# Scatter-matrix construction relative to the token split and the overflow table in the expert-pair pipeline

A Trainium2 kernel in Tile, reviewed for correctness before it was run.

## The reference

~~~python
import math
import jax, jax.numpy as jnp
from jax import lax
import numpy as np
D_MODEL = 1024
BATCH = 1
SEQ = 512
DEPTH = 1
HEAD_DIM = 64
N_MOBA_HEADS = 6
N_SB_HEADS = 6
N_MEM_HEADS = 4
MOBA_WIDTH = N_MOBA_HEADS * HEAD_DIM
SB_WIDTH = N_SB_HEADS * HEAD_DIM
MEM_WIDTH = N_MEM_HEADS * HEAD_DIM
N_MEM = 256
MOBA_BLOCK = 256
MOBA_TOPK = 3
MOBA_QCHUNK = 64
SB_QBLOCK = 128
N_BUCKETS = 32
MAX_DISTANCE = 128
N_GROUPS = 4
EXPERTS_PER_GROUP = 8
N_EXPERTS = N_GROUPS * EXPERTS_PER_GROUP
EXPERT_TOPK = 2
D_EXPERT = 512
MOE_BLOCK = 256
N_BRANCH = 3
PROJ_WIDTH = 3 * MOBA_WIDTH + 3 * SB_WIDTH + MEM_WIDTH + N_BRANCH * D_MODEL
DEEPNORM_ALPHA = (2.0 * DEPTH) ** 0.25
DEEPNORM_BETA = (8.0 * DEPTH) ** -0.25
LN_EPS = 1e-5
NEG = -1e30
kernel_name = "hybrid_moba_stickbreak_memxattn_hiermoe_deepnorm"
def layer_norm(x, g, b):
    xf = x.astype(jnp.float32)
    mu = xf.mean(-1, keepdims=True)
    var = jnp.square(xf - mu).mean(-1, keepdims=True)
    return ((xf - mu) * lax.rsqrt(var + LN_EPS) * g + b).astype(x.dtype)
def t5_bucket(rel):
    rel = jnp.maximum(rel, 0)
    max_exact = N_BUCKETS // 2
    rel_f = jnp.maximum(rel, 1).astype(jnp.float32)
    large = max_exact + (jnp.log(rel_f / max_exact) / math.log(MAX_DISTANCE / max_exact)
                         * (N_BUCKETS - max_exact)).astype(jnp.int32)
    large = jnp.minimum(large, N_BUCKETS - 1)
    return jnp.where(rel < max_exact, rel, large)
def split_heads(t, n_heads):
    B, S, _ = t.shape
    return t.reshape(B, S, n_heads, HEAD_DIM).transpose(0, 2, 1, 3)
def merge_heads(t):
    B, H, S, dh = t.shape
    return t.transpose(0, 2, 1, 3).reshape(B, S, H * dh)
def moba_attention(q, k, v, rel_bias):
    B, H, S, dh = q.shape
    dtype = q.dtype
    q, k, v = (t.astype(jnp.float32) for t in (q, k, v))
    scale = dh ** -0.5
    nb = -(-S // MOBA_BLOCK)
    pad = nb * MOBA_BLOCK - S
    k = jnp.pad(k, ((0, 0), (0, 0), (0, pad), (0, 0)))
    v = jnp.pad(v, ((0, 0), (0, 0), (0, pad), (0, 0)))
    kb = k.reshape(B, H, nb, MOBA_BLOCK, dh)
    vb = v.reshape(B, H, nb, MOBA_BLOCK, dh)
    k_mean = kb.mean(axis=3)
    topk = min(MOBA_TOPK, nb - 1)
    bias_ht = rel_bias.T.astype(jnp.float32)
    blk_ar = jnp.arange(MOBA_BLOCK)
    b_idx = jnp.arange(B)[:, None, None]
    h_idx = jnp.arange(H)[None, :, None]
    h_idx4 = jnp.arange(H)[None, :, None, None]
    def partial_attn(s, vals, eq):
        m = s.max(-1)
        p = jnp.exp(s - m[..., None])
        return m, p.sum(-1), jnp.einsum(eq, p, vals)
    def chunk(args):
        c, qc = args
        start = c * MOBA_QCHUNK
        q_pos = start + jnp.arange(MOBA_QCHUNK)
        own = start // MOBA_BLOCK
        k_own = lax.dynamic_index_in_dim(kb, own, axis=2, keepdims=False)
        v_own = lax.dynamic_index_in_dim(vb, own, axis=2, keepdims=False)
        rel = q_pos[:, None] - (own * MOBA_BLOCK + blk_ar)[None, :]
        s = jnp.einsum('bhqd,bhkd->bhqk', qc, k_own) * scale + bias_ht[:, t5_bucket(rel)][None]
        s = jnp.where(rel >= 0, s, NEG)
        stats = [partial_attn(s, v_own, 'bhqk,bhkd->bhqd')]
        if topk > 0:
            gate = jnp.einsum('bhqd,bhnd->bhqn', qc, k_mean)
            gate = jnp.where(jnp.arange(nb) < own, gate, NEG)
            _, sel = lax.top_k(gate, topk)
            for r in range(topk):
                idx = sel[..., r]
                k_sel = kb[b_idx, h_idx, idx]
                v_sel = vb[b_idx, h_idx, idx]
                rel = q_pos[:, None] - (idx[..., None] * MOBA_BLOCK + blk_ar)
                s = (jnp.einsum('bhqd,bhqkd->bhqk', qc, k_sel) * scale
                     + bias_ht[h_idx4, t5_bucket(rel)])
                s = jnp.where(r < own, s, NEG)
                stats.append(partial_attn(s, v_sel, 'bhqk,bhqkd->bhqd'))
        m = jnp.stack([st[0] for st in stats])
        l = jnp.stack([st[1] for st in stats])
        o = jnp.stack([st[2] for st in stats])
        w = jnp.exp(m - m.max(0))
        return (w[..., None] * o).sum(0) / (w * l).sum(0)[..., None]
    nc = S // MOBA_QCHUNK
    qcs = q.reshape(B, H, nc, MOBA_QCHUNK, dh).transpose(2, 0, 1, 3, 4)
    out = lax.map(chunk, (jnp.arange(nc), qcs))
    return out.transpose(1, 2, 0, 3, 4).reshape(B, H, S, dh).astype(dtype)
def stick_breaking_attention(q, k, v):
    B, H, S, dh = q.shape
    dtype = q.dtype
    scale = dh ** -0.5
    kf = k.astype(jnp.float32)
    vf = v.astype(jnp.float32)
    nqb = S // SB_QBLOCK
    qbs = q.astype(jnp.float32).reshape(B, H, nqb, SB_QBLOCK, dh).transpose(2, 0, 1, 3, 4)
    k_pos = jnp.arange(S)
    def block(args):
        i, qb = args
        q_pos = i * SB_QBLOCK + jnp.arange(SB_QBLOCK)
        strict = k_pos[None, :] < q_pos[:, None]
        z = jnp.einsum('bhqd,bhkd->bhqk', qb, kf) * scale
        log_keep = jnp.where(strict, jax.nn.log_sigmoid(-z), 0.0)
        log_stick = lax.cumsum(log_keep, axis=3, reverse=True) - log_keep
        a = jnp.where(strict, jnp.exp(jax.nn.log_sigmoid(z) + log_stick), 0.0)
        return jnp.einsum('bhqk,bhkd->bhqd', a, vf)
    out = lax.map(block, (jnp.arange(nqb), qbs))
    return out.transpose(1, 2, 0, 3, 4).reshape(B, H, S, dh).astype(dtype)
def memory_attention(q, k, v):
    scale = q.shape[-1] ** -0.5
    s = jnp.einsum('bhqd,bhmd->bhqm', q.astype(jnp.float32), k.astype(jnp.float32)) * scale
    p = jax.nn.softmax(s, axis=-1)
    return jnp.einsum('bhqm,bhmd->bhqd', p, v.astype(jnp.float32)).astype(q.dtype)
def hybrid_mixer(x, mem, w_in, w_mem_kv, rel_bias, w_br_moba, w_br_sb, w_br_mem, w_out):
    sizes = (MOBA_WIDTH, MOBA_WIDTH, MOBA_WIDTH, SB_WIDTH, SB_WIDTH, SB_WIDTH, MEM_WIDTH)
    offsets = []
    acc = 0
    for sz in sizes:
        acc += sz
        offsets.append(acc)
    proj = x @ w_in
    q_a, k_a, v_a, q_b, k_b, v_b, q_m, gate_logits = jnp.split(proj, offsets, axis=-1)
    y_a = merge_heads(moba_attention(split_heads(q_a, N_MOBA_HEADS), split_heads(k_a, N_MOBA_HEADS),
                                     split_heads(v_a, N_MOBA_HEADS), rel_bias))
    y_b = merge_heads(stick_breaking_attention(split_heads(q_b, N_SB_HEADS), split_heads(k_b, N_SB_HEADS),
                                               split_heads(v_b, N_SB_HEADS)))
    k_m, v_m = jnp.split(mem @ w_mem_kv, 2, axis=-1)
    y_m = merge_heads(memory_attention(split_heads(q_m, N_MEM_HEADS), split_heads(k_m, N_MEM_HEADS),
                                       split_heads(v_m, N_MEM_HEADS)))
    B, S, _ = x.shape
    gates = jax.nn.sigmoid(gate_logits.reshape(B, S, N_BRANCH, D_MODEL))
    merged = (gates[:, :, 0] * (y_a @ w_br_moba)
              + gates[:, :, 1] * (y_b @ w_br_sb)
              + gates[:, :, 2] * (y_m @ w_br_mem))
    return merged @ w_out
def hierarchical_moe(x, w_router_group, b_router_group, w_router_expert, b_router_expert,
                     w_gate, w_up, w_down):
    B, S, D = x.shape
    xt = x.reshape(-1, D)
    N = xt.shape[0]
    g_prob = jax.nn.softmax((xt @ w_router_group + b_router_group).astype(jnp.float32), axis=-1)
    g_p, g_idx = lax.top_k(g_prob, 1)
    e_logits = (xt @ w_router_expert + b_router_expert).astype(jnp.float32)
    e_logits = e_logits.reshape(N, N_GROUPS, EXPERTS_PER_GROUP)
    e_in_group = jnp.take_along_axis(e_logits, g_idx[:, :, None], axis=1)[:, 0]
    top_l, top_i = lax.top_k(e_in_group, EXPERT_TOPK)
    gate = g_p * jax.nn.softmax(top_l, axis=-1)
    expert = g_idx * EXPERTS_PER_GROUP + top_i
    M = N * EXPERT_TOPK
    flat_e = expert.reshape(M)
    flat_tok = jnp.arange(M) // EXPERT_TOPK
    flat_gate = gate.reshape(M)
    order = jnp.argsort(flat_e)
    e_sorted = flat_e[order]
    tok_sorted = flat_tok[order]
    gate_sorted = flat_gate[order]
    counts = jnp.bincount(flat_e, length=N_EXPERTS)
    padded = (counts + MOE_BLOCK - 1) // MOE_BLOCK * MOE_BLOCK
    start = jnp.cumsum(counts) - counts
    pstart = jnp.cumsum(padded) - padded
    dest = pstart[e_sorted] + (jnp.arange(M) - start[e_sorted])
    n_blocks = -(-M // MOE_BLOCK) + N_EXPERTS
    P = n_blocks * MOE_BLOCK
    x_pad = jnp.zeros((P, D), xt.dtype).at[dest].set(xt[tok_sorted])
    block_expert = jnp.clip(jnp.searchsorted(pstart + padded, jnp.arange(n_blocks) * MOE_BLOCK, side='right'),
                            0, N_EXPERTS - 1)
    def expert_block(args):
        xb, e = args
        h = jax.nn.silu(xb @ w_gate[e]) * (xb @ w_up[e])
        return h @ w_down[e]
    y_pad = lax.map(expert_block, (x_pad.reshape(n_blocks, MOE_BLOCK, D), block_expert)).reshape(P, D)
    y_assign = y_pad[dest] * gate_sorted[:, None].astype(y_pad.dtype)
    out = jax.ops.segment_sum(y_assign, tok_sorted, num_segments=N)
    return out.reshape(B, S, D)
def setup_inputs(seed: int = 0) -> dict:
    key = jax.random.key(seed)
    ks = jax.random.split(key, 20)
    f32 = jnp.float32
    L, D = DEPTH, D_MODEL
    def nrm(k, shape, scale):
        return jax.random.normal(k, shape, f32) * scale
    return {
        "x": nrm(ks[0], (BATCH, SEQ, D), 1.0),
        "mem": nrm(ks[1], (BATCH, N_MEM, D), 1.0),
        "w_in": nrm(ks[2], (L, D, PROJ_WIDTH), D ** -0.5),
        "w_mem_kv": nrm(ks[3], (L, D, 2 * MEM_WIDTH), D ** -0.5),
        "rel_bias": nrm(ks[4], (N_BUCKETS, N_MOBA_HEADS), 0.5),
        "w_br_moba": nrm(ks[5], (L, MOBA_WIDTH, D), MOBA_WIDTH ** -0.5),
        "w_br_sb": nrm(ks[6], (L, SB_WIDTH, D), SB_WIDTH ** -0.5),
        "w_br_mem": nrm(ks[7], (L, MEM_WIDTH, D), MEM_WIDTH ** -0.5),
        "w_out": nrm(ks[8], (L, D, D), D ** -0.5 * DEEPNORM_BETA),
        "ln1_g": 1.0 + nrm(ks[9], (L, D), 0.02),
        "ln1_b": nrm(ks[10], (L, D), 0.02),
        "w_router_group": nrm(ks[11], (L, D, N_GROUPS), D ** -0.5),
        "b_router_group": nrm(ks[12], (L, N_GROUPS), 0.01),
        "w_router_expert": nrm(ks[13], (L, D, N_EXPERTS), D ** -0.5),
        "b_router_expert": nrm(ks[14], (L, N_EXPERTS), 0.01),
        "w_gate": nrm(ks[15], (L, N_EXPERTS, D, D_EXPERT), D ** -0.5),
        "w_up": nrm(ks[16], (L, N_EXPERTS, D, D_EXPERT), D ** -0.5),
        "w_down": nrm(ks[17], (L, N_EXPERTS, D_EXPERT, D), D_EXPERT ** -0.5 * DEEPNORM_BETA),
        "ln2_g": 1.0 + nrm(ks[18], (L, D), 0.02),
        "ln2_b": nrm(ks[19], (L, D), 0.02),
    }
def reference(x, mem, w_in, w_mem_kv, rel_bias, w_br_moba, w_br_sb, w_br_mem, w_out, ln1_g, ln1_b,
              w_router_group, b_router_group, w_router_expert, b_router_expert,
              w_gate, w_up, w_down, ln2_g, ln2_b):
    for l in range(DEPTH):
        mix = hybrid_mixer(x, mem, w_in[l], w_mem_kv[l], rel_bias, w_br_moba[l], w_br_sb[l],
                           w_br_mem[l], w_out[l])
        x = layer_norm(DEEPNORM_ALPHA * x + mix, ln1_g[l], ln1_b[l])
        ffn = hierarchical_moe(x, w_router_group[l], b_router_group[l], w_router_expert[l],
                               b_router_expert[l], w_gate[l], w_up[l], w_down[l])
        x = layer_norm(DEEPNORM_ALPHA * x + ffn, ln2_g[l], ln2_b[l])
    return x
_drawn_inputs = setup_inputs
def setup_inputs(seed=0):
    import zlib
    import numpy as np
    out = dict(_drawn_inputs(seed))
    spreads = {}
    factors = {'b_router_group': 7.592, 'b_router_expert': 7.561, 'ln2_g': 2.913, 'ln2_b': 2.842}
    for name, (base, spread) in spreads.items():
        noise = np.random.default_rng([zlib.crc32(name.encode()), seed]).standard_normal(out[name].shape)
        drawn = base * np.exp(spread * noise) if base else spread * noise
        out[name] = __import__('jax').numpy.asarray(drawn.astype(out[name].dtype))
    for name, factor in factors.items():
        out[name] = (out[name] * factor).astype(out[name].dtype)
    return out
~~~

## The kernel before

This version deadlocked:

~~~text
DeadlockException: Deadlock detected!
Tile sel_4923 (needed by I-4925, InstTensorScalarPtr from kernel.py::633) is waiting for a slot of tag 'sel' (without tag= or offset=, a tile's tag is its name) of pool 'slots' (bufs=2); all of that tag's slots are held by sel_4373, sel_4667.
Tile r3_4329 (needed by I-4331, InstTensorTensor from kernel.py::699) is waiting for a slot of tag 'sT' of pool 'late' (bufs=1); all of that tag's slots are held by sT_4299.
Tile cb_4437 (needed by I-4438, InstMatmult from kernel.py::685) is waiting for a slot of tag 'cb' (without tag= or offset=, a tile's tag is its name) of pool 'ps2' (bufs=2); all of that tag's slots are held by cb_4400, cb_4404.
Tile r4_4934 (needed by I-4935, InstDMACopy from kernel.py::461) is waiting for a slot of tag 'r4' (without tag= or offset=, a tile's tag is its name) of pool 'ring4' (bufs=2); all of that tag's slots are held by r4_4176, r4_4911.
Tile r2_4937 (needed by I-4938, InstDMACopy from kernel.py::461) is waiting for a slot of tag 'r2' (without tag= or offset=, a tile's tag is its name) of pool 'ring2' (bufs=4); all of that tag's slots are held by r2_4582, r2_4597, r2_4599, r2_4678.
Tile r1_4978 (needed by I-4979, InstDMACopy from kernel.py::461) is waiting for a slot of tag 'r1' (without tag= or offset=, a tile's tag is its name) of pool 'ring1' (bufs=6); all of that tag's slots are held by r1_4681, r1_4690, r1_4693, r1_4719, r1_4722, r1_4731.
[cut]
~~~

Parts that the change does not touch are left out, as marked.

~~~python
import math
from contextlib import ExitStack
import numpy as np
import concourse.bass as bass
import concourse.tile as tile
from concourse import mybir
from concourse._compat import with_exitstack
from concourse.masks import make_identity
F32 = mybir.dt.float32
F32R = mybir.dt.float32r
BF16 = mybir.dt.bfloat16
I32 = mybir.dt.int32
U32 = mybir.dt.uint32
AF = mybir.ActivationFunctionType
ALU = mybir.AluOpType
AX = mybir.AxisListType
PSUM = bass.MemoryType.PSUM
DRAM = bass.MemoryType.DRAM
P = 128
S = 512
D = 1024
KT = D // P
TT = S // P
NE = 32
FE = 512
ALPHA = 2.0 ** 0.25
EPS = 1e-5
NEG = -1e30
N_EARLY = 7
WB, LOOK = 2, 1
F_M, F_A, F_B = 3.9, 3.9, 3.9
H = (slice(0, 64), slice(64, 128))
RA, RB, RC, RD = 6, 4, 4, 2
HALF = 2048
MIDP = 8
CW = 184
BIG = 8192.0
SHARED = ((1, 0), (1, 1), (2, 0), (2, 1))
XTB = 2
HTB = 1
FIRST = (2, 1)
OUT = ((0, 0), (0, 1), (1, 0), (1, 1), (2, 0), (3, 0), (2, 1), (3, 1))
ORDER = "G0 G1 T0 G2 L0 T1 G30 L1 R0 G31 A0 T2 L2 T3 R1 L3 R2 A1 R3 A2 A3"
@with_exitstack
def layer(ctx, tc, xT, xn, memT, w_qk, w_v, w_mk, w_mv, w_g, w_o, rb, oh, ln, wr, br,
# ... lines 46 to 48 left out
    def pool(name, bufs=1, space=None, side=None, waits=None):
# ... lines 50 to 56 left out
        return tc.tile_pool(**kw)
    cpool = ctx.enter_context(pool("const"))
    ident = cpool.tile([P, P], F32, name="ident")
    make_identity(nc, ident)
    sc.preload_act_table_set("natural_log_exp_and_others")
    def after(ins, first):
        tc.add_manual_dep(ins.ins, first.ins.name, mybir.DependencyInfo(mybir.DependencyClass.NoSync, mybir.DependencyReason.DATA),
# ... lines 64 to 74 left out
    xh = xp.tile([P, KT, S], F32R, name="xh")
    xl = xp.tile([P, KT, S], F32R, name="xl")
    yh = yp.tile([P, KT, S], F32R, name="yh")
    yl = yp.tile([P, KT, S], F32R, name="yl")
    vm = xp.tile([P, 2, 256], F32, name="vm")
    km = [[xp.tile([P, 256], F32R, name=f"km{i}{j}") for j in range(2)] for i in range(2)]
    identb = cpool.tile([P, P], BF16, name="identb")
    ve.tensor_copy(identb, ident)
    maskb = cpool.tile([P, P], BF16, name="maskb")
# ... lines 84 to 89 left out
    def bank(tag):
        return ps.tile([P, 512], F32, name=tag, tag=tag, bufs={"pj": 3, "z": 4, "y": 1}[tag])
    def wload(src, cols=1024, keep=None, parts=1):
        raw = wp.tile([P, 1024], F32, name="wraw", tag="wraw", bufs=3)
        if keep is not None:
            h, l = (keep.tile([P, 1024], F32R, name=f"wo{i}", tag=f"wo{i}", bufs=4) for i in "hl")
        else:
            h = wp.tile([P, 1024], F32R, name="wh", tag="wh", bufs=WB)
            l = wp.tile([P, 1024], F32R, name="wl", tag="wl", bufs=WB)
# ... lines 99 to 102 left out
        return h, l
    def mm3(o, pairs, start=True, stop=True):
        n = len(pairs)
        for i, (lh, ll, rh, rl) in enumerate(pairs):
            pe.matmul(o, lh, rh, start=start and i == 0, stop=False)
            pe.matmul(o, ll, rh, start=False, stop=False)
# ... lines 109 to 150 left out
    def put_q(res):
        def done(o):
            for a in range(2):
                qh = ap.tile([P, S], F32R, name="qh", tag="qh", bufs=4)
                ql = ap.tile([P, S], F32R, name="ql", tag="ql", bufs=4)
# ... lines 156 to 163 left out
    def put_k(res, n=S, dst=None):
        def done(o):
            for a in range(2):
                kk = ap.tile([P, S], F32R, name="kk", tag="kk", bufs=4) if dst is None else dst[a]
# ... lines 168 to 195 left out
    class Soft:
# ... lines 197 to 199 left out
        def scores(self):
# ... lines 201 to 203 left out
            for a in range(2):
# ... lines 205 to 207 left out
                s_ = ap.tile([P, S], F32, name="s_", tag="s_", bufs=4)
                st = ap.tile([P, 4], F32, name="st", tag="st", bufs=6)
# ... lines 210 to 218 left out
        def turn(self):
            w = self.w
            self.pT = []
            for a in range(2):
# ... lines 223 to 225 left out
                pT = ap.tile([P, 512], F32, name="pT", tag="pT", bufs=6)
# ... lines 227 to 251 left out
    class Stick(Soft):
        def scores(self):
# ... lines 254 to 256 left out
            for a in range(2):
# ... lines 258 to 261 left out
                keep = ap.tile([P, S], F32, name="keep", tag="keep", bufs=3)
                s_ = ap.tile([P, S], F32, name="s_", tag="s_", bufs=4)
# ... lines 264 to 271 left out
    mh = mp.tile([P, KT, 256], F32R, name="mh")
    ml = mp.tile([P, KT, 256], F32R, name="ml")
# ... lines 274 to 293 left out
    for c in range(2):
        raw = mp.tile([P, 1024], F32, name="mraw", tag="mraw", bufs=2)
# ... lines 296 to 304 left out
    for k2 in range(4):
        if k2 == 2:
            jobs.load(4)
        raw = mp.tile([P, 1024], F32, name="xraw", tag="xraw", bufs=4)
# ... lines 309 to 312 left out
    tmpt = mp.tile([P, P], F32, name="tmpt")
# ... lines 314 to 319 left out
    zero = ap.tile([P, S], F32, name="zero")
    ve.memset(zero, 0.0)
    va = ap.tile([P, TT, 384], F32, name="va")
    vb = ap.tile([P, TT, 384], F32, name="vb")
    gts = {}
    def add_gate(n):
        def done(o):
            t = gpool.tile([P, S], F32, name="gt", tag="gt", bufs=N_EARLY)
# ... lines 328 to 356 left out
    bh = biasp.tile([P, 6, S], F32, name="bh")
    dp = bstk.enter_context(pool("dscr", space=DRAM))
    rbt = biasp.tile([33, 6], F32, name="rbt")
    oht = biasp.tile([33, 384], F32, name="oht")
    vrow = biasp.tile([6, 384], F32, name="vrow")
    far = biasp.tile([P, 6], F32, name="far")
    scr = dp.tile([6, 384], F32, name="scr")
# ... lines 364 to 387 left out
    x1 = x1pool.tile([P, TT, D], F32, name="x1")
# ... lines 389 to 394 left out
    def add_branch(ct):
        def body(w):
            acc = gpool.tile([P, S], F32, name="macc", tag="macc", bufs=1)
            tmp = gpool.tile([P, S], F32, name="mtmp", tag="mtmp", bufs=1)
# ... lines 399 to 410 left out
            mg[ct] = (p.tile([P, S], F32R, name="mgh", tag="mgh", bufs=2),
                      p.tile([P, S], F32R, name="mgl", tag="mgl", bufs=2))
# ... lines 413 to 445 left out
    def ring():
        k = nring[0] % (RA + RB + RC + RD)
        nring[0] += 1
        if k < RB:
            return ring2.tile([P, HALF], F32, name="r2", tag="r2")
        if k < RA + RB:
            return ring1.tile([P, HALF], F32, name="r1", tag="r1")
        if k < RA + RB + RC:
            return ring3.tile([P, HALF], F32, name="r3", tag="r3")
        return ring4.tile([P, HALF], F32, name="r4", tag="r4")
# ... lines 456 to 479 left out
    lnb = op.tile([P, 2, D], F32, name="lnb")
    wrt = op.tile([P, KT * 40], F32, name="wrt")
    cs2 = op.tile([P, 160], F32, name="cs2")
    brt = op.tile([P, 40], F32, name="brt")
# ... lines 484 to 503 left out
    def bank3(tag):
        return ps.tile([P, 512], F32, name=tag, tag=tag, bufs={"gu": 2, "dn": 2, "xgp": 1, "ht": 1, "cb": 2}[tag])
    half = cpool.tile([P, 1], F32, name="half")
    ve.memset(half, -0.5)
    rw = op.tile([P, TT, 96], F32, name="rw")
    sm = op.tile([P, TT, 8], F32, name="sm")
    def norm(t, sm, gb, sp):
        v, x = sm[:, t, :], x1[:, t, :]
        ve.tensor_scalar(out=v[:, 2:3], in0=v[:, 0:1], scalar1=v[:, 1:2], scalar2=-1.0 / D, op0=ALU.add, op1=ALU.mult)
        sq = sp.tile([P, D], BF16, name="sq", tag="sq", bufs=1)
# ... lines 514 to 529 left out
    cs = rpool.tile([P, CW], F32, name="cs")
    nc.sync.dma_start(cs, cst[:, 0:CW])
    nc.sync.dma_start(cs2, cst[:, CW:CW + 160])
    t = xbp.tile([P, 3 * HALF], F32, name="xb", tag="xb")
# ... lines 534 to 536 left out
    i128b = rpool.tile([P, P], BF16, name="i128b")
    ve.tensor_copy(i128b, i128)
    tok1, npair, lim, tile0 = cs[:, 128:132], cs[:, 132:148], cs[:, 148:180], cs[:, 180:184]
    trib = rpool.tile([P, P], BF16, name="trib")
    oneb = rpool.tile([P, P], BF16, name="oneb")
    ve.tensor_copy(trib, cs2[:, 0:128])
    ve.memset(oneb, 1.0)
    e64b = rpool.tile([P, NE], BF16, name="e64b")
    ve.tensor_copy(e64b, cs2[:, 128:160])
    gmx = rpool.tile([P, TT, 16, 3], F32, name="gmx")
    d0 = rpool.tile([P, TT, 2, 16], F32, name="d0")
    ab = rpool.tile([P, TT, NE], BF16, name="ab")
    wk = rpool.tile([P, TT, 2, 2], F32, name="wk")
    oh2 = rpool.tile([P, TT, 2, NE], F32, name="oh2")
    dst = rpool.tile([P, TT, 2], F32, name="dst")
    i32 = i128[:, 0:NE]
    def turn_x(t):
        xts = []
        for c in range(2):
            tp = bank3("gu")
            xt = op.tile([P, 4, P], F32, name="xt", tag="xt", bufs=XTB)
# ... lines 558 to 563 left out
    def route(t, xts):
# ... lines 565 to 568 left out
        ix = op.tile([P, 16], U32, name="ix", tag="ix", bufs=2)
# ... lines 570 to 582 left out
    def rank(t):
# ... lines 584 to 593 left out
        junk = op.tile([P, NE], F32, name="junk", tag="junk", bufs=1)
# ... lines 595 to 601 left out
    def settle():
        lg, mg, m8 = rw[:, :, 0:4], rw[:, :, 72:80], rw[:, :, 80:88]
        q = op.tile([P, TT, 8], F32, name="rq")
# ... lines 605 to 611 left out
        g2 = op.tile([P, 2 * TT, 2, NE], F32, name="g2", tag="sq", bufs=1)[:, 0:TT]
# ... lines 613 to 619 left out
    class Pair:
        def __init__(self, p):
            self.p, self.y_h, self.y_l = p, [None, None], [None, None]
        def start(self):
            if self.p < 2:
                self.sel = gpool2.tile([P, TT, P], F32, name="sel", tag="sel", bufs=2)
            else:
                self.sel = gpool2.tile([P, 2 * TT, P], BF16, name="sel", tag="sel", bufs=2)[:, 0:TT, :]
            self.xg = gpool2.tile([P, KT, P], F32, name="xg", tag="xg", bufs=2)
# ... lines 629 to 646 left out
        def info(self):
# ... lines 648 to 655 left out
            si = ep.tile([P, 8], F32, name="si", tag="si", bufs=3)
# ... lines 657 to 659 left out
        def places(self, n=P):
            self.sT = late[0].tile([P, S], F32R, name="sT", tag="sT", bufs=1)
# ... lines 662 to 666 left out
        def room(self, c, dt=F32R):
            if dt is F32R:
                self.y_h[c] = late[0].tile([P, 512], F32R, name=f"y_h{c}", tag=f"y_h{c}", bufs=1)
            self.y_l[c] = late[0].tile([P, 512], dt, name=f"y_l{c}", tag=f"y_l{c}", bufs=1)
        def finish(self, c, o):
            if self.y_h[c] is None:
                sc.copy(self.y_l[c], o)
            else:
                split(self.y_h[c], self.y_l[c], o)
        def combine(self, ts, cs=(0, 1), sums=None, banks=("cb", "cb"), n=P):
            for t in ts:
                for c in cs:
                    o = bank3(banks[c])
                    r = slice(c * 512, (c + 1) * 512)
                    sT = self.sT[0:n, t * P:(t + 1) * P]
                    if self.y_h[c] is None:
                        pe.matmul(o, sT.bitcast(F32), self.y_l[c][0:n], start=True, stop=True)
                    else:
                        pe.matmul(o, sT, self.y_h[c][0:n], start=True, stop=False)
                        pe.matmul(o, sT, self.y_l[c][0:n], start=False, stop=True)
                    if sums is None:
                        ve.tensor_tensor(out=x1[:, t, r], in0=x1[:, t, r], in1=o, op=ALU.add)
                    else:
                        ve.scalar_tensor_tensor(out=x1[:, t, r], in0=x1[:, t, r], scalar=1.0, in1=o, op0=ALU.mult,
                                                op1=ALU.add, accum_out=sums[:, t, c:c + 1])
    xb = [None]
    def split3(c):
        r = slice(c * 512, (c + 1) * 512)
        for t in range(TT):
            d = late[0].tile([P, 512], F32, name="r3", tag=("sT", "sq")[t % 2], bufs=1)
            b = [xb[0][:, i, t, r] for i in range(3)]
            sc.copy(b[0], x1[:, t, r])
            ve.tensor_tensor(out=d, in0=x1[:, t, r], in1=b[0], op=ALU.subtract)
            sc.copy(b[1], d)
            ve.tensor_tensor(out=b[2], in0=d, in1=b[1], op=ALU.subtract)
    def split_gates():
        gmb[0] = g = late[0].tile([P, 3, TT, 16, 3], BF16, name="gmb")
        f = lambda a: a.rearrange("p t a c -> p (t a c)")
        r = late[0].tile([P, TT * 48], F32, name="gr", tag="sq", bufs=1)
        ve.tensor_copy(f(g[:, 0]), f(gmx))
        ve.tensor_tensor(out=r, in0=f(gmx), in1=f(g[:, 0]), op=ALU.subtract)
        ve.tensor_copy(f(g[:, 1]), r)
        ve.tensor_tensor(out=f(g[:, 2]), in0=r, in1=f(g[:, 1]), op=ALU.subtract)
    late, gmb = [None], [None]
    pairs = [Pair(p) for p in range(16)]
    pairs[0].start()
    first = []
    def project(t, cols=(0, 1)):
        ts = slice(t * P, (t + 1) * P)
        os_ = [bank3("dn") for c in cols]
        for ks in (range(3), range(3, 4)):
            for c, o in zip(cols, os_):
                r = slice(c * 512, (c + 1) * 512)
                mm3(o, [(mg[4 + k][0][:, ts], mg[4 + k][1][:, ts], wo[k][0][:, r], wo[k][1][:, r]) for k in ks],
                    start=ks[0] == 0, stop=ks[0] == 3)
        for c, o in zip(cols, os_):
            r = slice(c * 512, (c + 1) * 512)
            ve.scalar_tensor_tensor(out=x1[:, t, r], in0=x1[:, t, r], scalar=1.0, in1=o, op0=ALU.mult, op1=ALU.add,
                                    accum_out=sm[:, t, c:c + 1])
        if 1 in cols:
            norm(t, sm, lnb, op)
    def gather0(t):
        for k in range(KT):
            pe.matmul(first[k // 4][:, k % 4 * P:k % 4 * P + P], x1[:, t, k * P:(k + 1) * P], pairs[0].sel[:, t, :],
                      start=t == 0 and k % 4 == 0, stop=t == TT - 1, skip_group_check=True)
    def place(t):
        rank(t)
        pairs[0].select(t, (dst[:, t, 0:1], dst[:, t, 1:2]))
    with tc.manual_schedule(engines={mybir.EngineType.PE}):
        xt_ = {}
        for step in ORDER.split():
            t = int(step[1])
            if step[0] == "G":
                project(t, (0, 1) if len(step) == 2 else (int(step[2]),))
                if t == 0:
                    first += [bank3("xgp"), bank3("cb")]
            elif step[0] == "T":
                xt_[t] = turn_x(t)
            elif step[0] == "L":
                route(t, xt_[t])
            elif step[0] == "R":
                place(t)
            else:
                gather0(t)
        settle()
    for c in range(2):
        sc.copy(pairs[0].xg[:, 4 * c:4 * c + 4, :], first[c].rearrange("p (k t) -> p k t", t=P))
    over = []
    def overflow_table():
        ov = late[0].tile([P, 8, NE], F32, name="ov", tag="ov", bufs=1)
        ove = late[0].tile([1, 20], F32, name="ove")
        ovi = late[0].tile([1, 20], I32, name="ovi")
        dv = late[0].tile([P, TT, 2], F32, name="dv")
        over.extend((ovi, dv))
        ovt = late[0].tile([1, 16, NE], F32, name="ovt", tag="sT", bufs=1)
        cp = bank3("ht")[:, 0:NE]
        for t in range(TT):
            pe.matmul(cp, oneb, ab[:, t, :], start=t == 0, stop=t == TT - 1)
        cnt, nb, inc, exc = (ov[:, i, :] for i in range(4))
        ve.tensor_copy(cnt, cp)
        ve.tensor_scalar(out=nb, in0=cnt, scalar1=64.5, scalar2=None, op0=ALU.is_gt)
        for j in range(2, 8):
            ve.scalar_tensor_tensor(out=nb, in0=cnt, scalar=64.0 * j + 0.5, in1=nb, op0=ALU.is_gt, op1=ALU.add)
        ve.memset(ov[:, 4, :], 1.0)
        ve.tensor_tensor_scan(out=inc, data0=ov[:, 4, :], data1=nb, initial=0.0, op0=ALU.mult, op1=ALU.add)
        ve.tensor_tensor(out=exc, in0=inc, in1=nb, op=ALU.subtract)
        ve.tensor_tensor(out=ovt, in0=ov[0:1, 2:3, :].to_broadcast([1, 16, NE]),
                         in1=i128[0:1, 0:16].unsqueeze(2).to_broadcast([1, 16, NE]), op=ALU.is_le)
        ve.tensor_reduce(out=ove[:, 0:16], in_=ovt, axis=AX.X, op=ALU.add)
        ve.tensor_scalar(out=ove[:, 0:16], in0=ove[:, 0:16], scalar1=float(NE - 1), scalar2=None, op0=ALU.min)
        ve.tensor_copy(ove[:, 16:17], ov[0:1, 2, NE - 1:NE])
        ve.tensor_copy(ovi[:, 0:17], ove[:, 0:17])
        hi, low, base, rf = ov[:, 5, 0:8], ov[:, 5, 8:16], ov[:, 5, 16:24], ov[:, 5, 24:32]
        for t in range(TT):
            for j in range(2):
                ve.scalar_tensor_tensor(out=ov[:, 6, :], in0=oh2[:, t, j, :], scalar=1.0, in1=lim,
                                        op0=ALU.mult, op1=ALU.mult, accum_out=ov[:, 5, 16 + 2 * t + j:17 + 2 * t + j])
        ve.tensor_tensor(out=rf, in0=dst.rearrange("p a b -> p (a b)"), in1=base, op=ALU.subtract)
        ve.tensor_scalar(out=hi, in0=rf, scalar1=0.5 * BIG, scalar2=-BIG, op0=ALU.is_gt, op1=ALU.mult)
        ve.scalar_tensor_tensor(out=rf, in0=rf, scalar=63.5, in1=hi, op0=ALU.add, op1=ALU.add)
        ve.tensor_scalar(out=hi, in0=rf, scalar1=63.5, scalar2=None, op0=ALU.is_gt)
        for j in range(2, 8):
            ve.scalar_tensor_tensor(out=hi, in0=rf, scalar=64.0 * j - 0.5, in1=hi, op0=ALU.is_gt, op1=ALU.add)
        for t in range(TT):
            for j in range(2):
                ve.scalar_tensor_tensor(out=ov[:, 6, :], in0=oh2[:, t, j, :], scalar=1.0, in1=exc,
                                        op0=ALU.mult, op1=ALU.mult, accum_out=ov[:, 5, 16 + 2 * t + j:17 + 2 * t + j])
        ve.tensor_scalar(out=low, in0=base, scalar1=64.0, scalar2=-64.0, op0=ALU.mult, op1=ALU.add)
        ve.tensor_tensor(out=low, in0=low, in1=rf, op=ALU.add)
        ve.tensor_scalar(out=hi, in0=hi, scalar1=0.5, scalar2=-8192.0, op0=ALU.is_lt, op1=ALU.mult)
        ve.tensor_tensor(out=dv.rearrange("p a b -> p (a b)"), in0=low, in1=hi, op=ALU.add)
    ostk.close()
    ring3 = ctx.enter_context(pool("ring3", bufs=RC, waits="tile"))
    ep = ctx.enter_context(pool("ep", side="right", waits="tile"))
    ring4 = ctx.enter_context(pool("ring4", bufs=RD, side="right", waits="tile"))
    once = ExitStack()
    oncep = once.enter_context(pool("once", side="right", waits="tile"))
    t = oncep.tile([P, 2 * HALF], F32, name="once")
    ahead(2, [t[:, 0:HALF], t[:, HALF:]])
    ahead(RC + RD)
    after(sc.preload_act_table(AF.Silu), last_act[0])
    def fold(dst, src):
        a, b = H
        lo = ep.tile([P, 512], F32, name="lo", tag="lo", bufs=1)
        sc.copy(lo[a], src[b])
        dst = lo if dst is None else dst
        ve.tensor_tensor(out=dst[a], in0=src[a], in1=lo[a], op=ALU.add)
        return dst
    def colmm(o, n, lhs, rhs):
        for k in range(n):
            pe.matmul(o[H[k % 2]], lhs(k), rhs(k), start=k < 2, stop=k >= n - 2)
    def row(tag, dt=F32):
        return ep.tile([64, 512], dt, name=tag, tag=tag, bufs=1)
    def up(p, j):
        o = bank3("gu")
        for k in range(KT):
            for q in range(2):
                if k % 4 == 0:
                    w = held[q] = weights(2 * p + q, j, k // 4)
                pe.matmul(o[H[q]], pairs[p].xg[:, k, H[q]], held[q][:, k % 4 * 512:k % 4 * 512 + 512],
                          start=k == 0, stop=k == KT - 1)
        return o
    def hidden(p, g, u):
        gs = ep.tile([P, 512], F32, name="g", tag="g", bufs=1)
        hs = ep.tile([P, 512], F32, name="u", tag="u", bufs=1)
        sc.activation(out=gs, in_=g, func=AF.Silu)
        ve.scalar_tensor_tensor(out=hs, in0=u, scalar=pairs[p].si[:, 0:1], in1=gs, op0=ALU.mult, op1=ALU.mult)
        return hs
    def turn(u, n=P):
        hp = bank3("ht")
        for k in range(4):
            pe.transpose(hp[:, k * n:(k + 1) * n], u[:, k * P:(k + 1) * P], ident[0:n, 0:n])
        hT = late[0].tile([P, 4, P], F32, name="hT", tag="hT", bufs=1)
        sc.copy(hT[:, :, 0:n], hp[:, 0:4 * n].rearrange("p (k t) -> p k t", t=n))
        return hT
    def down(p, hT, c):
        pair = pairs[p]
        pair.room(c, F32 if p == 15 and c == 1 else F32R)
        o = bank3("dn")
        w = [weights(2 * p + q, 2, c) for q in range(2)]
        for k in range(4):
            for q in range(2):
                pe.matmul(o[H[q]], hT[:, k, H[q]], w[q][:, k * 512:(k + 1) * 512], start=k == 0, stop=k == 3)
        pair.finish(c, o)
    sm2 = rpool.tile([P, TT, 8], F32, name="sm2")
    held, lnb2 = [None, None], []
    def pair_step(p):
        g = up(p, 0)
        if p > 0:
            pairs[p - 1].combine((0,))
            pairs[p - 1].combine((1,), banks=("xgp", "ht"))
        u = up(p, 1)
        hs = hidden(p, g, u)
        if p == 0:
            once.close()
            late[0] = ctx.enter_context(pool("late", side="right", waits="tile"))
            split_gates()
        else:
            pairs[p - 1].combine((2,))
            pairs[p - 1].combine((3,), banks=("xgp", "ht"))
        if p < 15:
            pairs[p + 1].gather(0)
        hT = turn(hs)
        if p < 15:
            pairs[p + 1].gather(1, "cb" if p == 0 else "xgp")
            pairs[p + 1].info()
        pairs[p].places()
        for c in range(2):
            down(p, hT, c)
        if p == 0:
            xb[0] = xbp.tile([P, 3, TT, D], BF16, name="xb", tag="xb")
            split3(0)
            split3(1)
            for t in range(TT):
                sc.mul(x1[:, t, :], x1[:, t, :], ALPHA)
        if p == 1:
            overflow_table()
        if p == 15:
            lnt = ring().rearrange("p (a b) -> p a b", b=D)
            lnb2.append(lnt)
            for i in range(2):
                nc.sync.dma_start(lnt[:, i, :], ln[2 + i:3 + i, :].to_broadcast([P, D]))
    def last_sums(c):
        for t in range(TT):
            v, r = sm2[:, t, :], slice(c * 512, (c + 1) * 512)
            pairs[15].combine((t,), (c,), sm2, (("cb", "cb", "xgp", "ht")[t], ("gu", "gu", "cb", "cb")[t]))
            sq = late[0].tile([P, 512], BF16, name="sq2", tag="sq", bufs=1)
            sc.activation(out=sq, in_=x1[:, t, r], func=AF.Square, bias=v[:, 0:1], scale=-0.5 * D,
                          accum_out=v[:, 3 + c:4 + c])
    def last_norm(gb):
        def inner(t, halves=(0, 1)):
            for i in halves:
                h = slice(i * 512, (i + 1) * 512)
                ve.scalar_tensor_tensor(out=x1[:, t, h], in0=x1[:, t, h], scalar=sm2[:, t, 5:6], in1=gb[:, 0, h],
                                        op0=ALU.add, op1=ALU.mult)
        def outer(t, halves=(0, 1)):
            for i in halves:
                h = slice(i * 512, (i + 1) * 512)
                x, rs = x1[:, t, h], sm2[:, t, 7:8]
                if (t, i) in SHARED:
                    sc.mul(x, x, rs)
                    gp.tensor_tensor(out=x, in0=x, in1=gb[:, 1, h], op=ALU.add)
                else:
                    ve.scalar_tensor_tensor(out=x, in0=x, scalar=rs, in1=gb[:, 1, h], op0=ALU.mult, op1=ALU.add)
        def variance():
            v = [sm2[:, :, i] for i in range(8)]
            ve.scalar_tensor_tensor(out=v[3], in0=v[3], scalar=EPS * D ** 3 / 4.0, in1=v[4], op0=ALU.add, op1=ALU.add)
            ve.scalar_tensor_tensor(out=v[3], in0=v[3], scalar=4.0 / D ** 3, in1=v[6], op0=ALU.mult, op1=ALU.subtract)
            gp.tensor_tensor(out=v[7], in0=v[3], in1=half.to_broadcast([P, TT]), op=ALU.pow)
        m, d = sm2[:, :, 5], sm2[:, :, 6]
        ve.tensor_tensor(out=m, in0=sm2[:, :, 0], in1=sm2[:, :, 1], op=ALU.add)
        ve.tensor_scalar(out=m, in0=m, scalar1=-1.0 / D, scalar2=None, op0=ALU.mult)
        ve.scalar_tensor_tensor(out=d, in0=sm2[:, :, 0], scalar=2.0 / D, in1=m, op0=ALU.mult, op1=ALU.add)
        ve.tensor_tensor(out=d, in0=d, in1=d, op=ALU.mult)
        inner(0, (0,))
        variance()
        inner(0, (1,))
        inner(1, (0,))
        outer(0, (0,))
        inner(1, (1,))
        outer(0, (1,))
        outer(1)
        inner(2)
        outer(2)
        inner(3)
        outer(3)
        for t, i in OUT:
            h = slice(i * 512, (i + 1) * 512)
            nc.sync.dma_start(out[t * P:(t + 1) * P, h], x1[:, t, h])
    def choose(p):
        pairs[p].start()
        for t in range(TT):
            pairs[p].select(t)
    def steps(ps):
        for p in ps:
            if p + 1 < 16:
                choose(p + 1)
            pair_step(p)
    with tc.manual_schedule(engines={mybir.EngineType.PE}):
        pairs[0].info()
        steps(range(MIDP + 1))
    ahead(RA + RB + RC + RD - 2)
    ovi, dv = over
    nov = nc.values_load(ovi[0:1, 16:17], min_val=0, max_val=16)
    with tc.For_i(0, nov, 1) as i:
        e = nc.sync.value_load(ovi[0:1, bass.ds(i, 1)], min_val=0, max_val=NE - 1)
        pair = Pair(0)
        sel = gpool2.tile([P, 2, TT, 64], F32, name="sel_o", tag="sel", bufs=2)
        selb = gpool2.tile([P, 4 * TT, 64], BF16, name="selb_o", tag="sel", bufs=2)[:, 0:TT, :]
        for t in range(TT):
            for j in range(2):
                ve.tensor_scalar(out=sel[:, j, t, :], in0=i128[:, 0:64], scalar1=dv[:, t, j:j + 1], scalar2=None,
                                 op0=ALU.is_equal)
        ve.tensor_tensor(out=selb, in0=sel[:, 0], in1=sel[:, 1], op=ALU.add)
        ve.tensor_scalar(out=dv, in0=dv, scalar1=-64.0, scalar2=None, op0=ALU.add)
        sp = bank3("ht")
        for t in range(TT):
            for j in range(2):
                pe.matmul(sp[0:64, 0:2], sel[:, j, t, :], wk[:, t, j, :], start=t + j == 0, stop=t + j == TT)
        pair.si = ep.tile([P, 8], F32, name="si", tag="si", bufs=3)
        ve.tensor_copy(pair.si[0:64, 0:1], sp[0:64, 0:1])
        ve.tensor_copy(pair.si[0:64, 2:3], sp[0:64, 1:2])
        pair.xg = gpool2.tile([P, KT, P], F32, name="xg", tag="xg", bufs=2)
        o = bank3("xgp")
        for k in range(KT):
            for t in range(TT):
                for j in range(3):
                    pe.matmul(o[:, k * 64:(k + 1) * 64], xb[0][:, j, t, k * P:(k + 1) * P], selb[:, t, :],
                              start=t + j == 0, stop=t + j == TT + 1)
        sc.copy(pair.xg[:, :, 0:64], o.rearrange("p (k t) -> p k t", t=64))
        room = [ring(), ring()]
        def up1(j, t):
            w = [fetch(e, j, c, room[c]) for c in range(2)]
            o = bank3("gu")
            colmm(o, KT, lambda k: pair.xg[:, k, 0:64], lambda k: w[k // 4][:, k % 4 * 512:k % 4 * 512 + 512])
            return fold(t, o)
        g = up1(0, row("g"))
        u = up1(1, late[0].tile([64, 512], F32, name="uo", tag="sq", bufs=1))
        sc.activation(out=g, in_=g, func=AF.Silu)
        ve.scalar_tensor_tensor(out=u, in0=u, scalar=pair.si[0:64, 0:1], in1=g, op0=ALU.mult, op1=ALU.mult)
        hT = turn(u, 64)
        pair.places(64)
        for c in range(2):
            w = fetch(e, 2, c, room[c])
            o = bank3("dn")
            colmm(o, 4, lambda k: hT[:, k, 0:64], lambda k: w[:, k * 512:(k + 1) * 512])
            y = fold(None, o)
            pair.y_h[c] = ep.tile([P, 512], F32R, name="y_ho", tag="g", bufs=1)
            pair.y_l[c] = late[0].tile([P, 512], F32R, name="y_lo", tag="sq", bufs=1)
            split(pair.y_h[c][0:64], pair.y_l[c][0:64], y[0:64])
            pair.combine(range(TT), (c,), n=64)
    with tc.manual_schedule(engines={mybir.EngineType.PE}):
        steps(range(MIDP + 1, 16))
    with tc.manual_schedule(engines={mybir.EngineType.PE, mybir.EngineType.DVE, mybir.EngineType.Activation, mybir.EngineType.Pool,
                                     mybir.EngineType.SP}):
        last_sums(0)
        last_sums(1)
        last_norm(lnb2[0])
_ORDER = ["xT", "xn", "memT", "w_qk", "w_v", "w_mk", "w_mv", "w_g", "w_o", "rb", "oh", "ln", "wr", "br", "we", "cst"]
def layout(inputs):
    f=np.float32
    g=lambda n: np.asarray(inputs[n])
    x=g("x")[0]; mem=g("mem")[0]; w=g("w_in")[0]; wk=g("w_mem_kv")[0]
    def kp(a):
        return a.reshape(8,128,-1).transpose(1,0,2)
    c=np.ascontiguousarray
    qk=[]
    for p in range(3): qk+= [w[:,128*p:128*p+128], w[:,384+128*p:384+128*p+128]]
    for p in range(3): qk+= [w[:,1152+128*p:1152+128*p+128], w[:,1536+128*p:1536+128*p+128]]
    for p in range(2): qk+= [w[:,2304+128*p:2304+128*p+128]]
    d={}
    d["xT"]=c(kp(x.T.copy()).reshape(128,4096))
    d["xn"]=c(x)
    d["memT"]=c(kp(mem.T.copy()).reshape(128,2048))
    d["w_qk"]=c(np.stack([kp(a).reshape(128,1024) for a in qk]))
    wv=[]
    for o in (768,1920):
        a=kp(w[:,o:o+384])
        wv+=[a[:,2*i:2*i+2].reshape(128,768) for i in range(4)]
    d["w_v"]=c(np.stack(wv))
    d["w_mk"]=c(np.stack([kp(wk[:,128*p:128*p+128]).reshape(128,1024) for p in range(2)]))
    a=kp(wk[:,256:512]); d["w_mv"]=c(np.stack([a[:,4*i:4*i+4].reshape(128,1024) for i in range(2)]))
    wbr=np.concatenate([g("w_br_moba")[0],g("w_br_sb")[0],g("w_br_mem")[0]],0)
    gs=[]
    for ct in range(8):
        for b in range(3): gs.append(kp(w[:,2560+1024*b+128*ct:2560+1024*b+128*ct+128]).reshape(128,1024))
        gs.append(kp(wbr[:,128*ct:128*ct+128]).reshape(128,1024))
    d["w_g"]=c(np.stack(gs))
    d["w_o"]=c(g("w_out")[0].reshape(8,128,1024))
    d["rb"]=c(g("rel_bias"))
    oh=np.zeros((33,384),f)
    for m in range(383):
        rel=255-m
        if rel<0: oh[32,m]=-1e30; continue
        b=rel if rel<16 else min(31,16+int(np.log(rel/16.0)/np.log(8.0)*16))
        oh[b,m]=1
    d["oh"]=c(oh[:,382::-1][:,:383]) if 0 else c(np.concatenate([oh[:,382::-1],oh[:,383:]],1))
    d["ln"]=c(np.stack([g("ln1_g")[0],g("ln1_b")[0],g("ln2_g")[0],g("ln2_b")[0]]))
    wrr=np.concatenate([g("w_router_group")[0],np.zeros((1024,4),f),g("w_router_expert")[0]],1)
    d["wr"]=c(kp(wrr).reshape(128,8*40))
    br=np.concatenate([g("b_router_group")[0],np.full(4,-3e38,f),g("b_router_expert")[0]])
    d["br"]=c(br[None])
    wg,wu,wd=g("w_gate")[0],g("w_up")[0],g("w_down")[0]
    we=np.empty((32,3,128,4096),f)
    we[:,0]=wg.reshape(32,8,128,512).transpose(0,2,1,3).reshape(32,128,4096)
    we[:,1]=wu.reshape(32,8,128,512).transpose(0,2,1,3).reshape(32,128,4096)
    we[:,2]=wd.reshape(32,4,128,2,512).transpose(0,2,3,1,4).reshape(32,128,4096)
    d["we"]=we
    ar=np.arange
    cst=np.zeros((128,344),f)
    cst[:,0:128]=ar(128)
    cst[:,128:132]=ar(4)[None]*128+ar(128)[:,None]+1
    cst[:,132:148]=-128.0*ar(16)
    cst[:,148:180]=64*ar(32)+63.5
    cst[:,180:184]=ar(4)*128+1
    cst[:,184:312]=(ar(128)[:,None]<ar(128)[None])
    cst[0,312:344]=64*ar(32)
    d["cst"]=cst
    return d
def kernel(**inputs):
    import concourse.bacc as _bacc
    import concourse.tile as _tile
    from concourse import mybir as _mybir
    from concourse.bass_utils import run_bass_kernel_spmd as _run
    nc = _bacc.Bacc("TRN2", target_bir_lowering=False, num_devices=1)
    laid = layout(inputs)
    arrays, args = {}, []
    for name in _ORDER:
        a = laid[name]
        arrays[f"in_{name}_dram"] = a
        args.append(nc.dram_tensor(f"in_{name}_dram", a.shape, _mybir.dt.from_np(a.dtype), kind="ExternalInput").ap())
    args.append(nc.dram_tensor("out_0_dram", (S, D), F32, kind="ExternalOutput").ap())
    with _tile.TileContext(nc) as tc:
        layer(tc, *args)
    r = _run(nc, [arrays], core_ids=[0])
    return r.results[0]["out_0_dram"].reshape(1, S, D)
~~~

## The change

The change removes a build-time deadlock over the single `sT` slot of pool `late`. In step 0 the slot is now used first by the temporaries of `split3`, and in step 1 by `ovt` of `overflow_table`. Only then does `pairs[p].places()` build the pair's scatter matrix. The matrix still exists before the next step's `combine`, and no extra SBUF is spent.

~~~diff
--- before.py
+++ after.py
@@ -869,9 +869,8 @@
         hT = turn(hs)
         if p < 15:
             pairs[p + 1].gather(1, "cb" if p == 0 else "xgp")
             pairs[p + 1].info()
-        pairs[p].places()
         for c in range(2):
             down(p, hT, c)
         if p == 0:
             xb[0] = xbp.tile([P, 3, TT, D], BF16, name="xb", tag="xb")
@@ -880,8 +879,9 @@
             for t in range(TT):
                 sc.mul(x1[:, t, :], x1[:, t, :], ALPHA)
         if p == 1:
             overflow_table()
+        pairs[p].places()
         if p == 15:
             lnt = ring().rearrange("p (a b) -> p a b", b=D)
             lnb2.append(lnt)
             for i in range(2):
~~~

## The check

The check is the build for the chip, then a run in the instruction-level simulator with its race detector on. The run must end, and the outputs must be finite and agree with the reference within bounds. The ways it can end:

A. it passes
B. a data race: two accesses to the same memory (SBUF, PSUM or DRAM) that nothing orders, a PSUM bank conflict among them
C. a semaphore race: a wait that different increments can meet, or an increment or clear that is not ordered with a wait and can change what the wait sees
D. deadlock or hang: instructions wait on each other for ever, whether the build finds the cycle, the simulator stops, or the run times out
E. NaN or inf turns up in an output or on the way
F. wrong values: finite, but they differ from the reference by more than the check allows
G. a read of memory that was never written or still holds another tile's data, or an access out of bounds
H. the build refuses the kernel: no space, an operand or instruction that the hardware rules do not allow, or a check of the builder such as low-precision accumulation
I. the chip stops the program with an error

## The review, before the run

**The reported cycle, re-traced.** Before the change, tag `sT` (bufs=1) was first written in step 0 by `places()` (sT_4299) and then by `split3`'s `r3`. sT_4299 is released only after pair 0's `combine`, which adds into `x1`. That add must follow `split3`'s reads of `x1` and the `sc.mul(x1..., ALPHA)`. With `places()` last, the order of tag `sT` in step 0 is r3 (t=0, t=2) for c=0, r3 (t=0, t=2) for c=1, then sT(0). Each `r3` dies at its second subtraction. This cycle is gone.

**Step 1.** The order is now sT(0), `ovt`, sT(1). All four combines of pair 0 are issued in step 1 before `overflow_table()`, so sT(0) is released and `ovt` gets the slot. `ovt` dies at its `tensor_reduce`, and sT(1) follows. Safe.

**Straight-line steps 2 to 8 and 9 to 15.** The combines of p-1 precede `places()` of p in the same step, so one slot suffices. `y_h0/1` and `y_l0/1` follow the same pattern.

**si.** Three slots. si(p) now lives until the end of step p, beside si(p+1). si(p+2) is written in step p+1, so at most three are live. Safe.

**sel.** The earlier report shows only pairs 2 and 3 holding `sel`, while PE was stuck before pair 1's `places`. So `places` does not hold `sel`, and moving it costs nothing there.

**Order of data.** `combine(p)` reads `self.sT` one step later. The Python attribute is set before that call, and the generated semaphores order the DVE writes against the PE reads. No hand-written semaphore is touched.

**PSUM.** Tags and banks are unchanged. `cp` of `overflow_table` takes `ht` after `hT` was copied out. Safe.

**Numerics.** `split3` still reads `x1` before the ALPHA scaling, and the combine adds after it. Values are unchanged.

**The overflow loop deserves the least trust.** `steps(range(MIDP + 1))` runs p = 0..8. Step 8 ends with `pairs[8].places()`, so sT(8) holds the only slot of tag `sT`. Its readers are `pairs[p - 1].combine(...)` with p = 9. Those calls are in `steps(range(MIDP + 1, 16))`, written after `with tc.For_i(0, nov, 1) as i:`.

Inside the loop, `pair.places(64)` executes `late[0].tile([P, S], F32R, name="sT", tag="sT", bufs=1)`. It needs a slot while the only one belongs to sT(8). No instruction before or inside the loop reads sT(8) for the last time. Its release therefore lies behind the loop, and the loop's body cannot be scheduled without the slot. The combines of step 9 cannot be moved ahead of it, since the loop's own `combine` updates the same `x1` and uses the same PSUM tag `cb`.

The runtime trip count does not help. Even with `nov` = 0 the body must be allocated at build.

The other tags of the loop fit:
- `y_ho` and `y_lo` borrow `g` and `sq`, which leaves pair 8's `y_h0/1` and `y_l0/1` alone.
- `sel_o` and `selb_o` find both `sel` slots free, since sel(9) was consumed by the gathers and `info` of step 8.
- `xg` needs one slot beside xg(9).
- `si` needs one beside si(9).
- `room` takes the two ring slots that `ahead(RA + RB + RC + RD - 2)` leaves.

Only `sT` has no spare. The edit moves `places()` within step p but still before the loop, so it does not shorten sT(8)'s life past it. The old report would not have shown this, because scheduling stopped in the early steps. A second `sT` slot, another tag for the loop's matrix, or building sT(8) in step 9 would close it.

Chances: A 4%, B 1%, C 1%, D 90%, E 0%, F 1%, G 1%, H 2%, I 0%.

Forecast: D

## The result

The version deadlocked.

~~~text
DeadlockException: Deadlock detected!
Tile sT_6687 (needed by I-6502, BassTileLoopBlock from kernel.py::951) is waiting for a slot of tag 'sT' (without tag= or offset=, a tile's tag is its name) of pool 'late' (bufs=1); all of that tag's slots are held by sT_6456.
Tile r3_7033 (needed by I-7034, InstDMACopy from kernel.py::461) is waiting for a slot of tag 'r3' (without tag= or offset=, a tile's tag is its name) of pool 'ring3' (bufs=4); all of that tag's slots are held by r3_6466, r3_6468, r3_6470, r3_6472.
Tile r4_7202 (needed by I-7203, InstDMACopy from kernel.py::461) is waiting for a slot of tag 'r4' (without tag= or offset=, a tile's tag is its name) of pool 'ring4' (bufs=2); all of that tag's slots are held by r4_6474, r4_6476.
Tile r2_7219 (needed by I-7220, InstDMACopy from kernel.py::461) is waiting for a slot of tag 'r2' (without tag= or offset=, a tile's tag is its name) of pool 'ring2' (bufs=4); all of that tag's slots are held by r2_6478, r2_6480, r2_6482, r2_6484.
If the tiles on a line above must be live at the same time, raise bufs= for their tag or give some of them another tag.
  line 1079, in kernel: with _tile.TileContext(nc) as tc:
~~~

## The repair

A later version passed the same check. Against the failing version:

~~~diff
--- before.py
+++ after.py
@@ -874,19 +874,20 @@
             down(p, hT, c)
         if p == 0:
             xb[0] = xbp.tile([P, 3, TT, D], BF16, name="xb", tag="xb")
             split3(0)
             split3(1)
             for t in range(TT):
                 sc.mul(x1[:, t, :], x1[:, t, :], ALPHA)
         if p == 1:
             overflow_table()
-        pairs[p].places()
+        if p != MIDP:
+            pairs[p].places()
         if p == 15:
             lnt = ring().rearrange("p (a b) -> p a b", b=D)
             lnb2.append(lnt)
             for i in range(2):
                 nc.sync.dma_start(lnt[:, i, :], ln[2 + i:3 + i, :].to_broadcast([P, D]))
     def last_sums(c):
         for t in range(TT):
             v, r = sm2[:, t, :], slice(c * 512, (c + 1) * 512)
             pairs[15].combine((t,), (c,), sm2, (("cb", "cb", "xgp", "ht")[t], ("gu", "gu", "cb", "cb")[t]))
@@ -990,18 +991,19 @@
             w = fetch(e, 2, c, room[c])
             o = bank3("dn")
             colmm(o, 4, lambda k: hT[:, k, 0:64], lambda k: w[:, k * 512:(k + 1) * 512])
             y = fold(None, o)
             pair.y_h[c] = ep.tile([P, 512], F32R, name="y_ho", tag="g", bufs=1)
             pair.y_l[c] = late[0].tile([P, 512], F32R, name="y_lo", tag="sq", bufs=1)
             split(pair.y_h[c][0:64], pair.y_l[c][0:64], y[0:64])
             pair.combine(range(TT), (c,), n=64)
     with tc.manual_schedule(engines={mybir.EngineType.PE}):
+        pairs[MIDP].places()
         steps(range(MIDP + 1, 16))
     with tc.manual_schedule(engines={mybir.EngineType.PE, mybir.EngineType.DVE, mybir.EngineType.Activation, mybir.EngineType.Pool,
                                      mybir.EngineType.SP}):
         last_sums(0)
         last_sums(1)
         last_norm(lnb2[0])
 _ORDER = ["xT", "xn", "memT", "w_qk", "w_v", "w_mk", "w_mv", "w_g", "w_o", "rb", "oh", "ln", "wr", "br", "we", "cst"]
 def layout(inputs):
     f=np.float32
~~~

## Which parts matter

Each of these was run through the same check:

- only the part of the repair at lines 999 to 999 (from `steps(range(MIDP + 1, 16))`) of the failing version: passed the check

## Why

**The fault.** Pool `late` has one slot for tag `sT`, and the tile of pair 8 must keep it across a loop whose body needs the same slot.

**Code order.**
- `MIDP = 8`, so `steps(range(MIDP + 1))` runs p = 0 to 8. The last `pairs[p].places()` of that call is pair 8's, at the end of step 8. It writes `late[0].tile([P, S], F32R, name="sT", tag="sT", bufs=1)`.
- Next in the code come `ahead(RA + RB + RC + RD - 2)` and the loop `with tc.For_i(0, nov, 1) as i:`. Counting back from line 999 puts that `with` on line 951, the line the message gives for `BassTileLoopBlock`.
- In the loop's body, `pair.places(64)` asks for another `sT`.
- Behind the loop stands `steps(range(MIDP + 1, 16))`. Its first trip, p = 9, calls `pairs[p - 1].combine(...)`, the only reader of pair 8's `self.sT` in the printed lines.

**The cycle.** The holder, `sT_6456`, is earlier in the code than the waiter, `sT_6687`. The holder's slot comes back only after the combines of step 9. Those are written after the loop and cannot move ahead of it. The loop is scheduled as one block, so the whole block I-6502 waits for the slot its body needs. The loop waits for the release, and the release waits behind the loop. A trip count of zero would not help, since the body needs its slot when the kernel is built.

**The other lines of the message.** The `r3`, `r4` and `r2` lines name ring slots held by tiles numbered 6466 to 6484. These lie between `sT_6456` and `sT_6687`, which fits weights requested by `ahead(RA + RB + RC + RD - 2)`. Their waiters are numbered above 7000. They look like later loads stuck behind the same block. The bodies of `ahead` and `weights` are left out, so this is a reading of the numbers.

**What the edit did.** The old cycle, `places()` before `split3` in step 0, is gone from the report. Pair 8's `places()` stood before the loop in the old version too. The code therefore shows the second cycle as older than the edit and hidden by the first one. No run isolates this.

**The repair.** The added `pairs[MIDP].places()` before `steps(range(MIDP + 1, 16))` passed the check alone, so it is the part that decides. With it alone, step 8 still builds an `sT`. The call after the loop then binds `self.sT` to a new tile, and the combines of step 9 read that one. The first tile has no later reader, so its slot is free for the loop. The loop's own tile is read by its own `pair.combine(range(TT), (c,), n=64)` and freed there. The matrix for pair 8 then takes the slot after the loop.

This cures the fault: no `sT` needs to live across the loop, and the outputs agreed.

The guard `if p != MIDP:` is not needed to pass. It removes the build whose result nobody reads. Applied without the other hunk (not run), pair 8 would reach `combine` with no `self.sT` in the printed lines.

**Not settled.** What `places()` reads is in lines left out. If it reads `si`, then `si(8)`, `si(9)` and the loop's `si` together need exactly the three slots of that tag, and the passing runs show that whatever it needs fits. Whether a second `sT` slot would fit in SBUF was not run.

## On a chip

No harm on a chip, because the build stops with `DeadlockException` and there is no program to run. This rests on the tool message; what a hand-allocated version sharing that slot would do is not shown.

## The review in hindsight

The review was right in letter and in cause. The deciding step was: "Step 8 ends with `pairs[8].places()`, so sT(8) holds the only slot of tag `sT`", set beside `pair.places(64)` in the loop's body and the combines behind the loop. The message names that tag, that pool and that loop.

Two habits led there. It did not stop once the reported cycle was traced as gone, and it noted that the old report could not have shown the second one "because scheduling stopped in the early steps". It also listed other tags the loop borrows and found only `sT` without a spare, which the passing repair supports, since no other tag had to be changed. The list leaves out `hT`, `lo` and the PSUM tags of the loop.

Of its three remedies, "building sT(8) in step 9" is in substance the one that passed. The other two, a second slot and another tag for the loop's matrix, were not run.

One small gap: the `si` count covers only the failing order. Moving pair 8's `places()` behind the loop may keep `si(8)` live there as well, which would use all three slots. The review offered that remedy without counting this.

## What to carry to other kernels

When a tile is built before a loop and last read after it, count its slot as taken for the whole loop, then compare that with every tag the loop's body writes. A loop scheduled as one block needs its slots whatever its trip count. After a deadlock repair, walk the same tag through the rest of the kernel, since the report may stop short of a later cycle. If the tile can be rebuilt cheaply, building it after the loop is one way out; check that the loop does not change its inputs, and count their slots across the loop too.
